# A change to a kernel

A Trainium2 kernel in Tile. Each change is traced through the code before it is run; then its result is given, and at the end why.

## The inputs

From the reference program:

~~~python
D_MODEL = 1024
BATCH = 1
SEQ = 512
DEPTH = 1
D_MIX = D_MODEL
CONV_W = D_MIX // 4
LRU_W = (D_MIX - CONV_W) // 2
GLA_V = D_MIX - CONV_W - LRU_W
CONV_K = 31
LRU_CONV_K = 4
LRU_BLOCKS = 6
LRU_BW = LRU_W // LRU_BLOCKS
LRU_C = 8.0
GLA_HEADS = 4
GLA_DV = GLA_V // GLA_HEADS
GLA_DK = GLA_DV // 2
GLA_RANK = 16
GLA_TAU = 16.0
GLA_CHUNK = 64
IN_WIDTH = 2 * CONV_W + 2 * LRU_W + 2 * GLA_HEADS * GLA_DK + GLA_V + GLA_RANK + GLA_V
N_GROUPS = 4
EXPERTS_PER_GROUP = 4
TOP_K = 2
D_EXPERT = D_MODEL // 2
EPS = 1e-6
kernel_name = "hybrid_conv_rglru_gla_hmoe_adaln"
~~~

The reference program's inputs, by name, type and shape:

~~~text
x: float32 [1, 512, 1024]
c: float32 [1, 1024]
w_ada: float32 [1, 1024, 6144]
b_ada: float32 [1, 6144]
g_mix: float32 [1, 1024]
w_in: float32 [1, 1024, 2448]
conv_dw_w: float32 [1, 31, 256]
conv_dw_b: float32 [1, 256]
conv_ln_g: float32 [1, 256]
conv_ln_b: float32 [1, 256]
lru_conv_w: float32 [1, 4, 384]
lru_conv_b: float32 [1, 384]
lru_w_a: float32 [1, 6, 64, 64]
lru_b_a: float32 [1, 384]
lru_w_i: float32 [1, 6, 64, 64]
lru_b_i: float32 [1, 384]
lru_lam: float32 [1, 384]
gla_w_gate: float32 [1, 16, 192]
gla_b_gate: float32 [1, 192]
gla_norm_g: float32 [1, 384]
w_out: float32 [1, 1024, 1024]
g_ffn: float32 [1, 1024]
w_route_group: float32 [1, 1024, 4]
b_route_group: float32 [1, 4]
w_route_expert: float32 [1, 4, 1024, 4]
b_route_expert: float32 [1, 4, 4]
w_gate: float32 [1, 4, 4, 1024, 512]
w_up: float32 [1, 4, 4, 1024, 512]
w_down: float32 [1, 4, 4, 512, 1024]
g_final: float32 [1024]
~~~

## The kernel

This version passes the check below. Parts that the changes do not touch are left out, as marked.

~~~python
from contextlib import ExitStack
import concourse.bass as bass
import concourse.tile as tile
from concourse import mybir
from concourse.masks import make_identity
from concourse._compat import with_exitstack
F32 = mybir.dt.float32
F32R = mybir.dt.float32r
BF16 = mybir.dt.bfloat16
U32 = mybir.dt.uint32
AF = mybir.ActivationFunctionType
ALU = mybir.AluOpType
AX = mybir.AxisListType
PSUM = bass.MemoryType.PSUM
P = 128
D = 1024
T = 512
NT = T // P
KD = D // P
NE = 16
DE = 512
KE = DE // P
EPS = 1e-6
CHUNK = 64
NCH = T // CHUNK
NH = 4
DK = 48
DV = 96
TAU = 16.0
CONV_K = 31
PADIDX = 4096.0
AHEAD = 3
HELD = 13
# ... lines 34 to 41 left out
):
# ... lines 43 to 51 left out
    h2_dram = nc.dram_tensor("h2_rows", (T, D), F32, kind="Internal").ap()
    xo_dram = nc.dram_tensor("xo_rows", (T, D), F32, kind="Internal").ap()
    mod_dram = nc.dram_tensor("mod_rows", (4, D), F32, kind="Internal").ap()
    const = ctx.enter_context(tc.tile_pool(name="const", bufs=1))
    psum = ctx.enter_context(tc.tile_pool(name="psum", bufs=1, space=PSUM))
    def pbank(tag, bufs, name):
        return psum.tile([P, 512], F32, tag=tag, bufs=bufs, name=name)
    def big(name):
        return pbank("pz", 6, name)
    def small(name):
        return pbank("ps", 2, name)
    def mm3(ps, lh, ll, rh, rl, start, stop):
        nc.tensor.matmul(ps, lh, rh, start=start, stop=False)
        nc.tensor.matmul(ps, lh, rl, start=False, stop=False)
        nc.tensor.matmul(ps, ll, rh, start=False, stop=stop)
    def split(hi, lo, src):
        nc.scalar.copy(hi, src)
        return nc.vector.tensor_tensor(lo, src, hi.bitcast(F32), ALU.subtract)
    ident = const.tile([P, P], F32, name="ident")
    make_identity(nc, ident)
    ones = const.tile([P, P], F32, name="ones")
    nc.vector.memset(ones, 1.0)
    zeros = const.tile([P, 7 * 16], F32, name="zeros")
    nc.vector.memset(zeros, 0.0)
    mhalf = const.tile([P, 4], F32, name="mhalf")
    nc.vector.memset(mhalf, -0.5)
    posm = const.tile([P, NT, NE], F32, name="posm")
    wtab = const.tile([P, NT, NE, 3], BF16, name="wtab")
    ptab = const.tile([P, NT, 2], BF16, name="ptab")
    iota1 = const.tile([P, P], F32, name="iota1")
    neg = const.tile([P, 4], F32, name="neg")
    utri = const.tile([P, P], BF16, name="utri")
    onesb = const.tile([P, P], BF16, name="onesb")
    sidx = const.tile([P, NE], U32, name="sidx")
    swt = const.tile([P, NE], F32, name="swt")
    ltok = const.tile([P, 2], F32, name="ltok")
    cntmax = const.tile([1, 1], mybir.dt.int32, name="cntmax")
    def rstd_of(dst, src, n):
        nc.vector.tensor_scalar(dst, src, 1.0 / n, EPS, ALU.mult, ALU.add)
        return nc.gpsimd.tensor_tensor(dst, dst, mhalf[:, 0:dst.shape[1]], ALU.pow)
    def onehot(pool, po, name):
        oh = pool.tile([P, NT, P], BF16, tag="ohs", name=f"ohs{name}")
        nc.vector.tensor_tensor(oh, iota1[:, None, :].broadcast_to((P, NT, P)),
                                po[:, :, None].broadcast_to((P, NT, P)), ALU.is_equal)
        return oh
    def slot_rows(hots, si, name):
        ptb = small(f"ptb{name}")
        for j, oh in enumerate(hots):
            for i in range(NT):
                for v in range(2):
                    nc.tensor.matmul(ptb[:, j:j + 1], oh[:, i, :], ptab[:, i, v:v + 1], start=(i + v == 0),
                                     stop=(i == NT - 1 and v == 1))
        return nc.vector.tensor_scalar(si, ptb[:, 0:len(hots)], PADIDX, None, ALU.add)
    def slot_weights(hots, tabs, sw, name):
        pwt = small(f"pwt{name}")
        for j, (oh, ta) in enumerate(zip(hots, tabs)):
            for i in range(NT):
                nc.tensor.matmul(pwt[:, j * 3:j * 3 + 3], oh[:, i, :], ta[:, i, :], start=(i == 0), stop=(i == NT - 1))
        nc.vector.tensor_reduce(sw, pwt[:, 0:3 * len(hots)].rearrange("p (e v) -> p e v", v=3), axis=AX.X, op=ALU.add)
    fs = ctx.enter_context(ExitStack())
    lts = ctx.enter_context(ExitStack())
    gs = ctx.enter_context(ExitStack())
    es = ctx.enter_context(ExitStack())
    ls_ = ctx.enter_context(ExitStack())
    rings = []
    def add_ring(n, name, side="right"):
        pool = ctx.enter_context(tc.tile_pool(name=name, bufs=n, side=side, reuse_waits="tile"))
        rings.extend([pool] * n)
        return pool
    front = fs.enter_context(tc.tile_pool(name="front", bufs=1))
    wrp = gs.enter_context(tc.tile_pool(name="wrp", bufs=4, side="right"))
    hp = gs.enter_context(tc.tile_pool(name="hp", bufs=1, side="right"))
    early = es.enter_context(tc.tile_pool(name="early", bufs=1, side="right"))
    cs = early.tile([P, KD], F32, name="cs")
    nc.sync.dma_start(cs, c[0].rearrange("(p k) -> p k", k=KD))
    xin = []
    for i in range(NT):
        t = early.tile([P, D], F32, name=f"xin{i}", tag="xin", bufs=4)
        nc.sync.dma_start(t, x[i * P:(i + 1) * P, :])
        xin.append(t)
    gmr = hp.tile([8, P], F32, name="gmr")
    nc.gpsimd.dma_start(gmr, g_mix[0].rearrange("(k p) -> k p", p=P))
    hth = hp.tile([P, KD, T], F32R, name="hth")
    htl = hp.tile([P, KD, T], F32R, name="htl")
    vt = hp.tile([P, P], F32, name="vt")
    a1 = hp.tile([P, KD], F32, name="a1")
    sh1 = hp.tile([P, KD], F32, name="sh1")
    ca32 = hp.tile([P, KD, 32], F32, name="ca32")
    ca = early.tile([P, KD], F32, name="ca")
    nc.scalar.activation(ca, cs, AF.Silu)
    nc.vector.tensor_copy(ca32, ca[:, :, None].broadcast_to((P, KD, 32)))
    pv = small("pv")
    nc.tensor.transpose(pv[:, :8], gmr, ident[:8, :8])
    gmix = hp.tile([P, KD], F32, name="gmix")
    nc.vector.tensor_copy(gmix, pv[:, :8])
    xT = early.tile([P, KD, T], F32, name="xT")
    ss = early.tile([P, NT], F32, name="ss")
    rs = early.tile([P, NT], F32, name="rs")
    def ada_load(c0, n):
        wa = early.tile([P, KD, 2, 256], F32, tag="wa", bufs=3, name=f"wa{c0}")
        for s in range(2):
            nc.sync.dma_start(wa[:, :, s, 0:n],
                              w_ada[:, s * D + c0:s * D + c0 + n].rearrange("(p k) n -> p k n", k=KD))
        brow = early.tile([1, 2, 256], F32, tag="brow", bufs=2, name=f"brow{c0}")
        nc.sync.dma_start(brow[:, :, 0:n],
                          b_ada[:, 0:2 * D].rearrange("o (s n) -> o s n", s=2)[:, :, c0:c0 + n])
        return c0, n, wa, brow
    def ada_first(c0, n, wa, brow):
        pa = small(f"paa{c0}")
        for k in range(0, KD, 2):
            for q in range(4):
                nc.tensor.matmul(pa[32 * q:32 * q + 32, 0:n], ca32[:, k + q % 2, :], wa[:, k + q % 2, q // 2, 0:n],
                                 start=(k == 0), stop=(k == KD - 2 and q % 2 == 1))
        for q in (0, 2):
            nc.tensor.matmul(pa[32 * q:32 * q + 32, 0:n], ones[0:1, 0:32], brow[0:1, q // 2, 0:n],
                             start=False, stop=True)
        sa = early.tile([P, 256], F32, tag="sa", bufs=2, name=f"sa{c0}")
        nc.scalar.copy(sa[:, 0:n], pa[:, 0:n])
        pt = small(f"pat{c0}")
        m = n // P
        for h in range(m):
            nc.tensor.transpose(pt[:, h * P:(h + 1) * P], sa[:, h * P:(h + 1) * P], ident)
        sb = early.tile([P, 2, 4], F32, tag="sb", bufs=2, name=f"sb{c0}")[:, 0:m, :]
        nc.vector.tensor_copy(sb, pt[:, 0:n].rearrange("p (h q r) -> p h q r", h=m, r=32)[:, :, :, 0])
        ks = slice(c0 // P, c0 // P + m)
        nc.vector.tensor_tensor(sh1[:, ks], sb[:, :, 0], sb[:, :, 1], ALU.add)
        nc.vector.tensor_tensor(a1[:, ks], sb[:, :, 2], sb[:, :, 3], ALU.add)
        nc.vector.scalar_tensor_tensor(a1[:, ks], a1[:, ks], 1.0, gmix[:, ks], ALU.add, ALU.mult)
    def h_chunks(c0, n):
        for k in range(c0 // P, (c0 + n) // P):
            hf = early.tile([P, T], F32, tag="hf", bufs=2, name=f"hf{k}")
            nc.vector.tensor_scalar(hf, xT[:, k, :], a1[:, k:k + 1], sh1[:, k:k + 1], ALU.mult, ALU.add)
            made = split(hth[:, k, :], htl[:, k, :], hf)
        return made
    ahead = [ada_load(0, 128)]
    for i in range(NT):
        junk = early.tile([P, D], BF16, tag="junk", bufs=1, name=f"junk{i}")
        nc.scalar.activation(junk, xin[i], AF.Square, accum_out=ss[:, i:i + 1])
        normed = rstd_of(rs[:, i:i + 1], ss[:, i:i + 1], D)
        nc.vector.tensor_scalar_mul(xin[i], xin[i], rs[:, i:i + 1])
        if i == NT - 1:
            ada_first(*ahead[0])
        for hf in range(2):
            pt = big(f"pxt{i}{hf}")
            for kk in range(4):
                k = hf * 4 + kk
                nc.tensor.transpose(pt[:, kk * P:(kk + 1) * P], xin[i][:, k * P:(k + 1) * P], ident)
            copy = nc.vector.tensor_copy if hf else nc.scalar.copy
            copy(xT[:, hf * 4:hf * 4 + 4, i * P:(i + 1) * P], pt.rearrange("p (k t) -> p k t", k=4))
    def load_cols(raw, w, kk, cols):
        off = 0
        for s, n in cols:
            nc.sync.dma_start(raw[:, :, off:off + n],
                              w[kk * 256:(kk + 1) * 256, s:s + n].rearrange("(k p) n -> p k n", p=P))
            off += n
    def split_heads(hi, lo, src, last):
        n = src.shape[1] // DK
        hv = hi.rearrange("p (h q) -> p h q", q=64)
        lv = lo.rearrange("p (h q) -> p h q", q=64)
        sv = src[:, 0:n * DK].rearrange("p (h q) -> p h q", q=DK)
        zv = zeros.rearrange("p (h q) -> p h q", q=16)
        z = 1 if last is not None else 0
        with tc.issue_after(normed.ins):
            nc.gpsimd.tensor_copy(hv[:, z:, DK:], zv[:, 0:n - z])
            nc.gpsimd.tensor_copy(lv[:, z:, DK:], zv[:, 0:n - z])
        split(hv[:, :, 0:DK], lv[:, :, 0:DK], sv)
        if last is not None:
            split(hv[:, 0, DK:], lv[:, 0, DK:], last)
    taps = []
    def steps(name, cols, n, units=(), ntap=0, padded=False):
        raw = None
        for kd in range(KD):
            if kd % 2 == 0:
                raw = wrp.tile([P, 2, 384], F32, tag="wr", bufs=3, name=f"raw_{name}{kd}")
                load_cols(raw, w_in, kd // 2, cols)
            hi = wrp.tile([P, 384], F32R, tag="wh", name=f"hi_{name}{kd}")
            lo = wrp.tile([P, 384], F32R, tag="wl", name=f"lo_{name}{kd}")
            if padded:
                split_heads(hi[:, :n], lo[:, :n], raw[:, kd % 2, 0:NH * DK], None)
            else:
                split(hi[:, :n], lo[:, :n], raw[:, kd % 2, :n])
            yield kd, hi, lo
            for u in units[len(units) * kd // KD:len(units) * (kd + 1) // KD]:
                u()
            for _ in range(ntap):
                if taps:
                    taps.pop(0)()
    def group_cm(name, cols, nt, **kw):
        ps = [big(f"pz_{name}{i}") for i in range(nt)]
        for kd, hi, lo in steps(name, cols, nt * P, **kw):
            for i in range(nt):
                mm3(ps[i], hi[:, i * P:(i + 1) * P], lo[:, i * P:(i + 1) * P],
                    hth[:, kd, :], htl[:, kd, :], kd == 0, kd == KD - 1)
        return ps
    def group_tm(name, cols, n, **kw):
        ps = [big(f"pz_{name}{i}") for i in range(NT)]
        for kd, hi, lo in steps(name, cols, n, **kw):
            for i in range(NT):
                mm3(ps[i][:, :n], hth[:, kd, i * P:(i + 1) * P], htl[:, kd, i * P:(i + 1) * P],
                    hi[:, :n], lo[:, :n], kd == 0, kd == KD - 1)
        return ps
    def load_first(kk):
        rc = early.tile([P, 2, 512], F32, tag="rc", bufs=2, name=f"rc{kk}")
        load_cols(rc, w_in, kk, [(0, 512)])
        rq = early.tile([P, 2, 208], F32, tag="rq", bufs=2, name=f"rq{kk}")
        load_cols(rq, w_in, kk, [(1280, NH * DK), (2048, 16)])
        return rc, rq
    pcv = [big(f"pz_cv{i}") for i in range(4)]
    pq = [big(f"pz_q{i}") for i in range(2)]
    made = h_chunks(0, 128)
    firsts = [load_first(0)]
    ahead.extend([ada_load(128, 128), ada_load(256, 256)])
    for kd in range(KD):
        if kd % 2 == 0:
            rc, rq = firsts.pop(0)
        hi = early.tile([P, 512], F32R, tag="ch", bufs=3, name=f"hi_cv{kd}")
        lo = early.tile([P, 512], F32R, tag="cl", bufs=3, name=f"lo_cv{kd}")
        hq = early.tile([P, 256], F32R, tag="qh", bufs=3, name=f"hi_q{kd}")
        lq = early.tile([P, 256], F32R, tag="ql", bufs=3, name=f"lo_q{kd}")
        with tc.issue_after(made.ins if kd else normed.ins):
            split(hi, lo, rc[:, kd % 2, :])
        with tc.issue_after(made.ins):
            split_heads(hq, lq, rq[:, kd % 2, 0:NH * DK], rq[:, kd % 2, NH * DK:])
        if kd == 0:
            ada_first(*ahead[1])
            h_chunks(128, 128)
        for i in range(4):
            mm3(pcv[i], hi[:, i * P:(i + 1) * P], lo[:, i * P:(i + 1) * P],
                hth[:, kd, :], htl[:, kd, :], kd == 0, kd == KD - 1)
        if kd in (1, 2, 4):
            n = kd // 2 + 2
            firsts.append(load_first(n - 1))
            if n < 4:
                ahead.append(ada_load(n * 256, 256))
            ada_first(*ahead[n])
            h_chunks(*ahead[n][:2])
        for i in range(2):
            mm3(pq[i], hq[:, i * P:(i + 1) * P], lq[:, i * P:(i + 1) * P],
                hth[:, kd, :], htl[:, kd, :], kd == 0, kd == KD - 1)
    vecs = hp.tile([P, P], F32, name="vecs")
    nc.vector.memset(vecs, 0.0)
    R_CW, R_CB, R_LG, R_LB = 0, 62, 64, 66
    R_LCW, R_LCB, R_BA, R_BI, R_LAM, R_GB = 68, 80, 83, 86, 89, 92
    nc.sync.dma_start(vecs[R_CW:R_CW + 62], conv_dw_w[0].rearrange("t (h p) -> (t h) p", p=P))
    nc.sync.dma_start(vecs[R_CB:R_CB + 2], conv_dw_b[0].rearrange("(k p) -> k p", p=P))
    nc.sync.dma_start(
        vecs[R_GB:R_GB + 2].rearrange("r (a q) -> r a q", q=64)[:, :, 0:DK],
        gla_b_gate[0].rearrange("(r a q) -> r a q", a=2, q=DK))
    for r, n, v in ((R_LG, 2, conv_ln_g), (R_LB, 2, conv_ln_b),
                    (R_LCB, 3, lru_conv_b), (R_BA, 3, lru_b_a), (R_BI, 3, lru_b_i), (R_LAM, 3, lru_lam)):
        nc.sync.dma_start(vecs[r:r + n], v[0].rearrange("(k p) -> k p", p=P))
    nc.sync.dma_start(vecs[R_LCW:R_LCW + 12], lru_conv_w[0].rearrange("t (h p) -> (t h) p", p=P))
    pv2 = small("pv2")
    nc.tensor.transpose(pv2[:, :94], vecs[:94, :], ident[:94, :94])
    nc.vector.tensor_copy(vt[:, :94], pv2[:, :94])
    gbn = hp.tile([P, 2], F32, name="gbn")
    nc.vector.tensor_scalar(gbn, vt[:, R_GB:R_GB + 2], -1.0, None, ALU.mult)
    wgp = hp.tile([P, 2 * P], F32, name="wgp")
    with tc.issue_after(normed.ins):
        nc.gpsimd.memset(wgp, 0.0)
    nc.sync.dma_start(wgp[48:64, :].rearrange("r (h q) -> r h q", q=64)[:, :, 0:DK],
                      gla_w_gate[0].rearrange("r (h q) -> r h q", q=DK))
    gnb = hp.tile([P, NH * DV], F32, name="gnb")
    bda = hp.tile([P, 3, P], F32, name="bda")
    bdi = hp.tile([P, 3, P], F32, name="bdi")
    with tc.issue_after(normed.ins):
        nc.gpsimd.memset(bda, 0.0)
        nc.gpsimd.memset(bdi, 0.0)
    for s in range(2):
        nc.sync.dma_start(bda[s * 64:s * 64 + 64, :, s * 64:s * 64 + 64],
                          lru_w_a[0].rearrange("(i s) a b -> s a i b", s=2)[s])
        nc.sync.dma_start(bdi[s * 64:s * 64 + 64, :, s * 64:s * 64 + 64],
                          lru_w_i[0].rearrange("(i s) a b -> s a i b", s=2)[s])
    io = early.tile([P, P], mybir.dt.int32, name="io")
    with tc.issue_after(normed.ins):
        nc.gpsimd.iota(io, pattern=[[1, P]], base=1, channel_multiplier=0)
        nc.gpsimd.tensor_copy(iota1, io)
        pio = early.tile([P, 1], mybir.dt.int32, name="pio")
        nc.gpsimd.iota(pio, pattern=[[0, 1]], base=0, channel_multiplier=1)
        tio = early.tile([P, NT], mybir.dt.int32, name="tio")
        nc.gpsimd.iota(tio, pattern=[[P, NT]], base=-int(PADIDX), channel_multiplier=0)
        nc.gpsimd.tensor_copy(ptab[:, :, 0], pio.broadcast_to((P, NT)))
        nc.gpsimd.tensor_copy(ptab[:, :, 1], tio)
        nc.gpsimd.tensor_scalar(neg, iota1[:, 0:4], 8.0, None, ALU.subtract)
        nc.gpsimd.memset(utri, 1.0)
        nc.gpsimd.affine_select(out=utri, in_=utri, pattern=[[1, P]], compare_op=ALU.is_ge, fill=0.0,
                                base=-1, channel_multiplier=-1)
        nc.gpsimd.memset(onesb, 1.0)
    es.close()
    mid = gs.enter_context(tc.tile_pool(name="mid", bufs=1, side="right", reuse_waits="tile"))
    tmp = gs.enter_context(tc.tile_pool(name="tmp", bufs=2, side="right", reuse_waits="tile"))
    gla = ls_.enter_context(tc.tile_pool(name="gla", bufs=1, side="right", reuse_waits="tile"))
    wbp = ls_.enter_context(tc.tile_pool(name="wbp", bufs=2, side="right", reuse_waits="tile"))
    def t512(name, tag="t", bufs=8):
        return tmp.tile([P, T], F32, tag=tag, bufs=bufs, name=name)
    pab = {}
    def ada_second(j, k):
        col = 2 * D + j * 2048
        if k == 0:
            pab[j] = big(f"pab{j}")
        wa = wbp.tile([P, 2048], F32, tag="wb", name=f"wb{j}{k}")
        nc.sync.dma_start(wa, w_ada[:, col:col + 2048].rearrange("(p k) n -> p k n", k=KD)[:, k, :])
        for q in range(4):
            nc.tensor.matmul(pab[j][32 * q:32 * q + 32, :], ca32[:, k, :], wa[:, q * 512:(q + 1) * 512],
                             start=(k == 0), stop=False)
        if k == KD - 1:
            brow = wbp.tile([1, 2048], F32, tag="wb", name=f"browb{j}")
            nc.sync.dma_start(brow, b_ada[:, col:col + 2048])
            for q in range(4):
                nc.tensor.matmul(pab[j][32 * q:32 * q + 32, :], ones[0:1, 0:32],
                                 brow[0:1, q * 512:(q + 1) * 512], start=False, stop=True)
            sa = wbp.tile([P, 512], F32, tag="wb", name=f"sab{j}")
            nc.scalar.copy(sa, pab[j])
            nc.sync.dma_start(mod_dram.rearrange("(j r) (h n) -> j (r h) n", j=2, h=2)[j], sa[0:P:32, :])
    def ada_units(js):
        return [lambda j=j, k=k: ada_second(j, k) for j, k in js]
    def mixed(*lists):
        keyed = [((n + 0.5) / len(l), m, u) for m, l in enumerate(lists) for n, u in enumerate(l)]
        return [u for _, _, u in sorted(keyed, key=lambda q: q[:2])]
    zq = [t512(f"zq{p}") for p in range(2)]
    for p in range(2):
        nc.scalar.copy(zq[p], pq[p])
    upad = mid.tile([P, 2, CONV_K - 1 + T], F32, name="upad")
    nc.vector.memset(upad[:, :, 0:CONV_K - 1], 0.0)
    cacc = mid.tile([P, 2, T], F32, name="cacc")
    for h in range(2):
        sg = t512(f"sg{h}")
        last_act = nc.scalar.activation(sg, pcv[2 + h], AF.Sigmoid)
        nc.vector.tensor_tensor(upad[:, h, CONV_K - 1:], pcv[h], sg, ALU.mult)
    def tap(h, t):
        r = R_CW + 2 * t + h
        w = vt[:, r:r + 1]
        if t == 0:
            nc.vector.tensor_scalar(cacc[:, h, :], upad[:, h, 0:T], w, vt[:, R_CB + h:R_CB + h + 1],
                                    ALU.mult, ALU.add)
        else:
            nc.vector.scalar_tensor_tensor(cacc[:, h, :], upad[:, h, t:t + T], w, cacc[:, h, :],
                                           ALU.mult, ALU.add)
    taps.extend([lambda h=h, t=t: tap(h, t) for t in range(CONV_K) for h in range(2)])
    scanm = gla.tile([P, T], F32, name="scanm")
    nc.gpsimd.memset(scanm, 1.0)
    nc.gpsimd.memset(scanm.rearrange("p (n c) -> p n c", c=CHUNK)[:, :, 0:1], 0.0)
    at = [gla.tile([P, T], F32, name=f"at{h}") for h in range(NH)]
    bt = [gla.tile([P, NCH, DV], F32, name=f"bt{h}") for h in range(NH)]
    kdt = [[gla.tile([P, NT, P], F32, name=f"kdt{p}{o}") for o in range(2)] for p in range(2)]
    dec = [gla.tile([P, NCH], F32, name=f"dec{p}") for p in range(2)]
    nb = [gla.tile([P, T], F32, name=f"nb{p}") for p in range(2)]
    df = [gla.tile([P, T], F32, name=f"df{p}") for p in range(2)]
    vs = gla.tile([P, NT, NH * DV], F32, name="vs")
    cmask = gla.tile([P, CHUNK], U32, name="cmask")
    cm32 = gla.tile([P, CHUNK], F32, name="cm32")
    nc.gpsimd.memset(cm32, 1.0)
    for hf in range(2):
        nc.gpsimd.affine_select(out=cm32[hf * 64:hf * 64 + 64, :], in_=cm32[hf * 64:hf * 64 + 64, :],
                                pattern=[[1, CHUNK]], compare_op=ALU.is_ge, fill=0.0, base=0,
                                channel_multiplier=-1)
    nc.gpsimd.tensor_copy(cmask, cm32)
    cl = mid.tile([P, 3], F32, name="cl")
    ncl = mid.tile([P, 3], F32, name="ncl")
    lam = vt[:, R_LAM:R_LAM + 3]
    sp = [mid.tile([P, 3], F32, name=f"sp{i}") for i in range(4)]
    ge, gm, cum = {}, {}, {}
    acts = [last_act]
    def act(out, in_, func, **kw):
        with tc.issue_after(acts[-1].ins):
            acts.append(nc.scalar.activation(out, in_, func, **kw))
    def gate1(p):
        pg = small(f"pg{p}")
        nc.tensor.matmul(pg, wgp[:, p * P:(p + 1) * P], zq[0], start=True, stop=True)
        ge[p] = t512(f"lge{p}")
        nc.scalar.activation(ge[p], pg, AF.Abs, bias=vt[:, R_GB + p:R_GB + p + 1])
        gm[p] = t512(f"lgm{p}")
        nc.scalar.activation(gm[p], pg, AF.Relu, bias=gbn[:, p:p + 1], scale=-1.0)
    def gate2(p):
        act(ge[p], ge[p], AF.Exp, scale=-1.0)
    def lam1():
        nc.scalar.activation(sp[0], lam, AF.Abs)
        act(sp[0], sp[0], AF.Exp, scale=-1.0)
        nc.vector.tensor_scalar(sp[1], sp[0], 1.0, None, ALU.add)
    def gate3(p):
        act(ge[p], ge[p], AF.Ln, bias=ones[:, 0:1])
    def lam2():
        act(sp[2], sp[1], AF.Ln)
        nc.vector.tensor_scalar(sp[1], sp[1], 1.0, None, ALU.subtract)
        nc.vector.tensor_scalar(sp[3], sp[1], 0.0, None, ALU.is_equal)
        nc.vector.tensor_tensor(sp[1], sp[1], sp[3], ALU.add)
        nc.vector.tensor_tensor(sp[2], sp[2], sp[3], ALU.add)
        nc.vector.reciprocal(sp[1], sp[1])
        nc.vector.tensor_tensor(sp[2], sp[2], sp[1], ALU.mult)
        nc.vector.tensor_tensor(sp[2], sp[2], sp[0], ALU.mult)
        nc.vector.tensor_scalar(sp[1], lam, -1.0, 0.0, ALU.mult, ALU.max)
        nc.vector.tensor_tensor(sp[2], sp[2], sp[1], ALU.add)
        nc.vector.tensor_scalar(cl, sp[2], -8.0, None, ALU.mult)
        nc.vector.tensor_scalar(ncl, sp[2], 8.0, None, ALU.mult)
    def gate4(p):
        nc.vector.scalar_tensor_tensor(gm[p], gm[p], -1.0, ge[p], ALU.mult, ALU.subtract)
        cum[p] = t512(f"cum{p}")
        nc.vector.tensor_tensor_scan(cum[p], scanm, gm[p], 0.0, ALU.mult, ALU.add)
    def gate5(p):
        eb = t512(f"eb{p}")
        act(eb, cum[p], AF.Exp, scale=1.0 / TAU)
        for a in range(2):
            r = slice(a * 64, a * 64 + 64)
            nc.vector.scalar_tensor_tensor(at[2 * p + a][r, :], zq[p][r, :], DK ** -0.5, eb[r, :],
                                           ALU.mult, ALU.mult)
    def gate6(p):
        cv = cum[p].rearrange("p (n c) -> p n c", c=CHUNK)
        act(dec[p], cv[:, :, CHUNK - 1], AF.Exp, scale=1.0 / TAU)
        act(nb[p], cum[p], AF.Exp, scale=-1.0 / TAU)
        nc.vector.tensor_tensor(df[p].rearrange("p (n c) -> p n c", c=CHUNK),
                                cv[:, :, CHUNK - 1:CHUNK].broadcast_to((P, NCH, CHUNK)), cv, ALU.subtract)
        act(df[p], df[p], AF.Exp, scale=1.0 / TAU)
    both = range(2)
    gates = [lambda p=p: gate1(p) for p in both] + [lambda p=p: gate2(p) for p in both] + [lam1] \
        + [lambda p=p: gate3(p) for p in both] + [lam2] \
        + [lambda p=p, g=g: g(p) for p in both for g in (gate4, gate5, gate6)]
    pz = group_cm("lx", [(512, 384)], 3, ntap=2, units=mixed(gates, ada_units([(0, k) for k in range(4)])))
    xps, xb = [], [gla.tile([P, T], F32, name=f"xb{i}") for i in range(3)]
    ra = [gla.tile([P, T], F32, name=f"ra{i}") for i in range(3)]
    th = [gla.tile([P, T], F32, name=f"th{i}") for i in range(3)]
    hl = [mid.tile([P, T], F32, name=f"hl{i}") for i in range(3)]
    for i in range(3):
        xp = tmp.tile([P, 3 + T], F32, tag="xp", bufs=3, name=f"xp{i}")
        nc.gpsimd.memset(xp[:, 0:3], 0.0)
        nc.scalar.copy(xp[:, 3:], pz[i])
        xps.append(xp)
    def lru_tap(i, t):
        r = R_LCW + 3 * t + i
        w = vt[:, r:r + 1]
        if t == 0:
            nc.vector.tensor_scalar(xb[i], xps[i][:, 0:T], w, vt[:, R_LCB + i:R_LCB + i + 1], ALU.mult, ALU.add)
        else:
            nc.vector.scalar_tensor_tensor(xb[i], xps[i][:, t:t + T], w, xb[i], ALU.mult, ALU.add)
    def lru_gates(i):
        pr = small(f"pr{i}")
        nc.tensor.matmul(pr, bda[:, i, :], xb[i], start=True, stop=True)
        act(ra[i], pr, AF.Sigmoid, bias=vt[:, R_BA + i:R_BA + i + 1])
        pi = small(f"pi{i}")
        nc.tensor.matmul(pi, bdi[:, i, :], xb[i], start=True, stop=True)
        ig = t512(f"ig{i}")
        act(ig, pi, AF.Sigmoid, bias=vt[:, R_BI + i:R_BI + i + 1])
        nc.vector.tensor_tensor(xb[i], ig, xb[i], ALU.mult)
# ... lines 494 to 498 left out
    for p in range(2):
        kin.append(t512(f"kin{p}"))
        nc.vector.tensor_tensor(kin[p], pz[p], nb[p], ALU.mult)
        nc.vector.tensor_tensor(df[p], pz[p], df[p], ALU.mult)
    def gla_k(p):
        pk = small(f"pk{p}")
        for i in range(NT):
            nc.tensor.transpose(pk[:, i * P:(i + 1) * P], df[p][:, i * P:(i + 1) * P], ident)
        for o in range(2):
            own, oth = slice(o * 64, o * 64 + 64), slice((1 - o) * 64, (1 - o) * 64 + 64)
            nc.scalar.copy(kdt[p][o][own], pk[own, :].rearrange("p (i c) -> p i c", c=P))
            nc.gpsimd.memset(kdt[p][o][oth], 0.0)
# ... lines 511 to 525 left out
    def lru_decay(i):
        act(th[i], ra[i], AF.Tanh, scale=ncl[:, i:i + 1])
        act(ra[i], ra[i], AF.Exp, scale=cl[:, i:i + 1])
        nc.scalar.activation(hl[i], ra[i], AF.Square)
        nc.vector.scalar_tensor_tensor(th[i], hl[i], 1.0, th[i], ALU.add, ALU.mult)
# ... lines 531 to 536 left out
    def gla_v(h):
        a = h % 2
        ro = slice((1 - a) * 64, (1 - a) * 64 + 64)
        for pp in range(2):
            nc.scalar.copy(bt[h][ro, pp::2, :], vs[pp * 64:pp * 64 + 64, :, h * DV:(h + 1) * DV])
        nc.gpsimd.memset(bt[h][a * 64:a * 64 + 64, 0, :], 0.0)
# ... lines 543 to 558 left out
    on = mid.tile([P, NT, NH * DV], F32, name="on")
    nc.sync.dma_start(gnb, gla_norm_g[0].rearrange("(o g) -> o g", o=1).broadcast_to((P, NH * DV)))
    def gla_out(i):
# ... lines 562 to 568 left out
        oss = tmp.tile([P, NH], F32, tag="oss", name=f"oss{i}")
# ... lines 570 to 575 left out
    def lru_scan(i):
        act(th[i], th[i], AF.Sqrt)
        nc.vector.tensor_tensor(xb[i], xb[i], th[i], ALU.mult)
        nc.vector.tensor_tensor_scan(hl[i], ra[i], xb[i], 0.0, ALU.mult, ALU.add)
# ... lines 580 to 588 left out
    modp = ctx.enter_context(tc.tile_pool(name="modp", bufs=4, reuse_waits="tile"))
    ring0 = add_ring(4, "ring0", side="left")
    mix = lts.enter_context(tc.tile_pool(name="mix", bufs=1, reuse_waits="tile"))
    mth = mix.tile([P, KD, T], F32R, name="mth")
    mtl = mix.tile([P, KD, T], F32R, name="mtl")
# ... lines 594 to 598 left out
    for kk in order:
        rawo[kk] = ring0.tile([P, 2, D], F32, tag="raw", name=f"raw_o{kk}")
        nc.sync.dma_start(rawo[kk], w_out[kk * 256:(kk + 1) * 256].rearrange("(k p) n -> p k n", p=P))
    def row_tile(name):
        return modp.tile([P, D], F32, tag="row", name=name)
    def bcast(dst, row):
        nc.sync.dma_start(dst, row.rearrange("(o n) -> o n", o=1).broadcast_to((P, D)))
    wr = front.tile([P, KD, 32], F32, name="wr")
    nc.gpsimd.memset(wr, 0.0)
    br = front.tile([1, 20], F32, name="br")
    gt1, a2, gffn, sh2 = (row_tile(n) for n in ("gt1", "a2", "gffn", "sh2"))
    sh2r = front.tile([KD, P], F32, name="sh2r")
    sh2c = front.tile([P, KD], F32, name="sh2c")
    lgc = front.tile([P, 20], F32, name="lgc")
# ... lines 613 to 625 left out
    def mod_logits():
        psh = small("psh")
        nc.tensor.transpose(psh[:, 0:KD], sh2r, ident[:KD, :KD])
        nc.vector.tensor_copy(sh2c, psh[:, 0:KD])
        plc = small("plc")
        for k in range(KD):
            nc.tensor.matmul(plc[0:1, 0:20], sh2c[:, k:k + 1], wr[:, k, 0:20], start=(k == 0), stop=(k == KD - 1))
        nc.vector.tensor_tensor(br, plc[0:1, 0:20], br, ALU.add)
        plb = small("plb")
        nc.tensor.matmul(plb[:, 0:20], ones[0:1, :], br, start=True, stop=True)
        nc.vector.tensor_copy(lgc, plb[:, 0:20])
    o256 = mid.tile([P, P], F32, name="o256")
    nc.gpsimd.memset(o256, 1.0 / 256.0)
    crs = mid.tile([P, NT], F32, name="crs")
    ln = {}
    def ln_mean():
        pm = small("pm")
        for h in range(2):
            nc.tensor.matmul(pm, o256, cacc[:, h, :], start=(h == 0), stop=(h == 1))
        for h in range(2):
            nc.vector.tensor_tensor(cacc[:, h, :], cacc[:, h, :], pm, ALU.subtract)
            ln[h] = t512(f"csq{h}")
            nc.scalar.activation(ln[h], cacc[:, h, :], AF.Square)
# ... lines 649 to 661 left out
    def ln_out(h):
        nc.vector.tensor_tensor(cacc[:, h, :], cacc[:, h, :], ln["r"], ALU.mult)
        cu = t512(f"cu{h}")
        act(cu, cacc[:, h, :], AF.Silu, scale=vt[:, R_LG + h:R_LG + h + 1],
            bias=vt[:, R_LB + h:R_LB + h + 1])
        split(mth[:, h, :], mtl[:, h, :], cu)
    def lru_out(i):
        nc.vector.tensor_tensor(ge[i], ge[i], hl[i], ALU.mult)
        split(mth[:, 2 + i, :], mtl[:, 2 + i, :], ge[i])
# ... lines 671 to 673 left out
    for i in range(NT):
        sog = tmp.tile([P, NH * DV], F32, tag="sog", bufs=2, name=f"sog{i}")
        act(sog, pz[i][:, :NH * DV], AF.Silu)
        nc.vector.tensor_tensor(on[:, i, :], on[:, i, :], sog, ALU.mult)
    def og_out(i):
        pt = small(f"pot{i}")
        for cch in range(3):
            nc.tensor.transpose(pt[:, cch * P:(cch + 1) * P], on[:, i, cch * P:(cch + 1) * P], ident)
        split(mth[:, 5:8, i * P:(i + 1) * P], mtl[:, 5:8, i * P:(i + 1) * P],
              pt[:, :3 * P].rearrange("p (k t) -> p k t", k=3))
    wop = lts.enter_context(tc.tile_pool(name="wop", bufs=3, reuse_waits="tile"))
    def w_half(pool, name, col, bufs):
        for kk in order:
            for k in range(2):
                hi = pool.tile([P, 512], F32R, tag="wh", bufs=bufs, name=f"hi_o{name}{kk}{k}")
                lo = pool.tile([P, 512], F32R, tag="wl", bufs=bufs, name=f"lo_o{name}{kk}{k}")
                split(hi, lo, rawo[kk][:, k, col:col + 512])
                yield kk * 2 + k, hi, lo
    ps0 = [big(f"py0{i}") for i in range(NT)]
    first, final = 2, KD - 1
    for n, (kd, hi, lo) in enumerate(w_half(wop, "0", 0, 3)):
# ... lines 695 to 700 left out
    late = lts.enter_context(tc.tile_pool(name="late", bufs=1, reuse_waits="tile"))
    xt = [late.tile([P, D], F32, name=f"xt{i}") for i in range(NT)]
# ... lines 703 to 705 left out
    def yres(i, half, ps):
        t = late.tile([P, 512], F32, tag="yr", bufs=1, name=f"yr{half}{i}")
        cs_ = slice(half * 512, half * 512 + 512)
        nc.vector.tensor_tensor(t, ps, gt1[:, cs_], ALU.mult)
        nc.vector.tensor_tensor(xt[i][:, cs_], xt[i][:, cs_], t, ALU.add)
    sel = late.tile([P, 20], F32, name="sel")
# ... lines 712 to 714 left out
    lg = front.tile([P, NT, 20], F32, name="lg")
    ss2 = late.tile([P, NT], F32, name="ss2")
    xas = [late.tile([P, D], F32, name=f"xa{i}") for i in range(NT)]
    pls = {}
    def route_half(i, hf):
# ... lines 720 to 726 left out
        h2t = late.tile([P, 4, P], F32, tag="h2t", bufs=2, name=f"h2t_{i}{hf}")
# ... lines 728 to 731 left out
        pls[i, hf] = late.tile([P, P], F32, tag=f"pls{hf}", bufs=1 if hf else NT, name=f"pls{i}{hf}")
        nc.scalar.copy(pls[i, hf], pl[:, 0:P])
    def project(tiles, units=()):
        py = {i: big(f"py1{i}") for i in tiles}
        units, held = list(units), []
        for n, step in enumerate(w_half(wop, f"1{tiles[0]}", 512, 3)):
            held.append(step)
            if KD - 3 <= n < KD - 1:
                continue
# ... lines 741 to 748 left out
    def route(i):
        route_half(i, 1)
        nc.sync.dma_start(xo_dram[i * P:(i + 1) * P, :], xt[i])
        junk = late.tile([P, D], BF16, tag="junk2", bufs=1, name=f"junk2{i}")
        nc.scalar.activation(junk, xt[i], AF.Square, accum_out=ss2[:, i:i + 1])
        rstd_of(ss2[:, i:i + 1], ss2[:, i:i + 1], D)
        pl2 = small(f"pl2{i}")
        for hf in range(2):
            nc.tensor.matmul(pl2[:, 0:20], pls[i, hf], sel, start=(hf == 0), stop=(hf == 1))
        nc.vector.scalar_tensor_tensor(lg[:, i, :], pl2[:, 0:20], ss2[:, i:i + 1], lgc, ALU.mult, ALU.add)
    def rows(i):
        xa = xas[i]
        nc.vector.scalar_tensor_tensor(xa, xa, ss2[:, i:i + 1], sh2, ALU.mult, ALU.add)
        nc.sync.dma_start(h2_dram[i * P:(i + 1) * P, :], xa)
    for i in range(NT):
        yres(i, 0, ps0[i])
    py = project((0, 1))
    for i in range(2):
        yres(i, 1, py[i])
    py = project((2, 3), [lambda i=i: [route_half(n, 0) for n in (i, i + 1)] for i in (0, 2)]
                 + [lambda i=i: route(i) for i in (0, 1)])
# ... lines 770 to 786 left out
    mw = ctx.enter_context(tc.tile_pool(name="mw", bufs=3, reuse_waits="tile"))
    hpool = ctx.enter_context(tc.tile_pool(name="hot", bufs=4, reuse_waits="tile"))
    rts = ctx.enter_context(ExitStack())
    def scatter(y, si):
        nc.gpsimd.indirect_dma_start(out=xo_dram, out_offset=bass.IndirectOffsetOnAxis(ap=si, axis=0),
                                     in_=y, in_offset=None, bounds_check=T - 1, oob_is_err=False,
                                     compute_op=ALU.add)
    rt = rts.enter_context(tc.tile_pool(name="rt", bufs=1, reuse_waits="tile"))
    def r_(shape, name, dt=F32):
        return rt.tile(shape, dt, name=name)
# ... lines 797 to 799 left out
        def wide(t):
            return t.unsqueeze(dims).broadcast_to(shape)
# ... lines 802 to 834 left out
    def gather(e):
        g = gat[e % 3]
        nc.gpsimd.indirect_dma_start(out=g, out_offset=None, in_=h2_dram,
                                     in_offset=bass.IndirectOffsetOnAxis(ap=sidx[:, e:e + 1], axis=0),
                                     bounds_check=T - 1, oob_is_err=False)
        return g
    hots, placed = [], []
    for e in range(2):
        hots.append(onehot(hpool, posm[:, :, e], f"{e}"))
        placed.append(slot_rows(hots[e:], sidx[:, e:e + 1], f"{e}"))
        gather(e)
    pc = small("pcnt")
# ... lines 847 to 878 left out
    def pair_onehot(e):
        pair_hots[e] = [onehot(hpool, posm[:, :, n], f"{n}") for n in (e, e + 1)]
    def pair_slots(e):
        hots = pair_hots.pop(e)
        slot_rows(hots, sidx[:, e:e + 2], f"{e}")
        slot_weights(hots, [wtab[:, :, n, :] for n in (e, e + 1)], swt[:, e:e + 2], f"{e}")
# ... lines 885 to 888 left out
    for e in range(NE + 1):
        for w, ex, k in ((w_gate, e, KD), (w_up, e, KD), (w_down, e - 1, KE)):
            if 0 <= ex < NE:
                chunks.extend((w[ex], k, s, f"{'gud'[(w_gate, w_up, w_down).index(w)]}{ex}{s}") for s in range(2))
    raws = {}
    nring = len(rings)
    loads = []
    def after(d, other):
        tc.add_manual_dep(d.ins, other.ins.name, mybir.DependencyInfo(
            mybir.DependencyClass.Sync, mybir.DependencyReason.DATA), reason="few at a time")
    def load_chunk(i, *first):
        if i >= len(chunks):
            return
        src, k, s, name = chunks[i]
        raw = rings[i % nring].tile([P, k // 2, 4096 // k], F32, tag="raw", name=f"raw_{name}")
        d = nc.sync.dma_start(raw, src.rearrange("(k p) n -> p k n", p=P)[:, s * (k // 2):(s + 1) * (k // 2), :])
        if len(loads) >= AHEAD:
            after(d, loads[-AHEAD])
        for other in first:
            after(d, other)
        loads.append(d)
        raws[i] = raw
    for i in range(HELD):
# ... lines 912 to 914 left out
    def split_quarter(i, s):
# ... lines 916 to 921 left out
        hi = mw.tile([P, k // 4, 4096 // k], F32R, tag="mh", name=f"mh_{chunks[i][3]}{s}")
        lo = mw.tile([P, k // 4, 4096 // k], F32R, tag="ml", name=f"ml_{chunks[i][3]}{s}")
# ... lines 924 to 931 left out
    with tc.If(most > P):
        with tc.tile_pool(name="ov", bufs=1) as ov:
            with tc.For_i(0, NE, 1) as e:
                pe_ = ov.tile([P, NT], F32, name="ov_pos")
                te = ov.tile([P, NT, 3], BF16, name="ov_tab")
                nc.vector.tensor_copy(pe_, posm[:, :, bass.ds(e, 1)].rearrange("p i e -> p (i e)"))
                nc.vector.tensor_copy(te, wtab[:, :, bass.ds(e, 1), :].rearrange("p i e v -> p (i e) v"))
                def weights(w, k, name):
                    t = ov.tile([P, k, 4096 // k], F32, tag="ov_w", name=name)
                    nc.sync.dma_start(t, w[bass.ds(e, 1)].rearrange("e (k p) n -> p (e k) n", p=P))
                    return t
                for b in range(1, NT):
                    nc.vector.tensor_scalar(pe_, pe_, float(P), None, ALU.subtract)
                    si = ov.tile([P, 1], U32, tag="ov_si", name=f"ov_si{b}")
                    sw = ov.tile([P, 1], F32, tag="ov_sw", name=f"ov_sw{b}")
# ... lines 947 to 949 left out
                    g = ov.tile([P, D], F32, tag="ov_g", name=f"ov_g{b}")
# ... lines 951 to 954 left out
                    gx = ov.tile([P, KD, P], F32, tag="ov_x", name=f"ov_x{b}")
# ... lines 956 to 966 left out
                    sa = ov.tile([P, DE], F32, tag="ov_sa", name=f"ov_sa{b}")
                    nc.scalar.activation(sa, pa, AF.Silu)
                    hid = ov.tile([P, KE, P], F32, tag="ov_hid", name=f"ov_hid{b}")
# ... lines 970 to 973 left out
                    ht = ov.tile([P, KE, P], F32, tag="ov_ht", name=f"ov_ht{b}")
                    nc.vector.tensor_copy(ht, pt.rearrange("p (k t) -> p k t", k=KE))
                    y = ov.tile([P, D], F32, tag="ov_y", name=f"ov_y{b}")
# ... lines 977 to 985 left out
    with ExitStack() as ms:
        me = ms.enter_context(tc.tile_pool(name="me", bufs=2, reuse_waits="tile"))
        used, shared = [0], [None]
        def quarters():
            for _ in range(2):
                with tc.issue_after(warmed.ins):
                    pair = [split_quarter(used[0], s) for s in range(2)]
                yield from pair
                used[0] += 1
        def xtrans(e, g):
            xh = me.tile([P, KD, P], F32R, tag="xh", name=f"xh{e}")
            xl = me.tile([P, KD, P], F32R, tag="xl", name=f"xl{e}")
            for hf in range(2):
                pt = small(f"pgt{e}{hf}")
                for kk in range(4):
                    k = hf * 4 + kk
                    nc.tensor.transpose(pt[:, kk * P:(kk + 1) * P], g[:, k * P:(k + 1) * P], ident)
                split(xh[:, hf * 4:hf * 4 + 4, :], xl[:, hf * 4:hf * 4 + 4, :],
                                pt.rearrange("p (k t) -> p k t", k=4))
            return xh, xl
        def proj(ps, xs, name):
            xh, xl = xs
            for s, (hi, lo) in enumerate(quarters()):
                for kk in range(2):
                    k = s * 2 + kk
                    mm3(ps, xh[:, k, :], xl[:, k, :], hi[:, kk, :], lo[:, kk, :], k == 0, k == KD - 1)
        def hid_t(e, hid):
            pt = small(f"pht{e}")
            for k in range(KE):
                nc.tensor.transpose(pt[:, k * P:(k + 1) * P], hid[:, k, :], ident)
            pt = pt.rearrange("p (k t) -> p k t", k=KE)
            hh = me.tile([P, KE - 1, P], F32R, tag="hh", bufs=2, name=f"hh{e}")
            hlo = me.tile([P, KE - 1, P], F32R, tag="hlo", bufs=1, name=f"hlo{e}")
            shared[0] = nc.scalar.copy(hh, pt[:, 0:KE - 1, :])
            nc.vector.tensor_tensor(hlo, pt[:, 0:KE - 1, :], hh.bitcast(F32), ALU.subtract)
            ht = me.tile([P, P], F32, tag="ht", bufs=1, name=f"ht{e}")
            nc.scalar.copy(ht, pt[:, KE - 1, :])
            return hh, hlo, ht
# ... lines 1024 to 1026 left out
            def half(k, hi, lo, hf):
                cols = slice(hf * 512, hf * 512 + 512)
                if lo is None:
                    nc.tensor.matmul(ps[hf], ht, hi[:, 0, cols], start=False, stop=True)
                else:
                    mm3(ps[hf], hh[:, k, :], hlo[:, k, :], hi[:, 0, cols], lo[:, 0, cols], k == 0, False)
# ... lines 1033 to 1042 left out
        def whole(e, hs):
            *_, ps = down(e, hs)
            load_chunk(used[0] - 1 + nring)
            scatter(scaled(e, ps), sidx[:, e:e + 1])
        def scaled(e, ps):
            y = me.tile([P, D], F32, tag="ye", bufs=3, name=f"ye{e}")
            for hf in range(2):
                cols = slice(hf * 512, hf * 512 + 512)
                nc.vector.tensor_tensor(y[:, cols], ps[hf], gt2[:, cols], ALU.mult)
            return y
        warm = me.tile([P, 1], F32, tag="s3", name="warm")
# ... lines 1054 to 1058 left out
        for e in range(NE):
# ... lines 1060 to 1078 left out
            sa = me.tile([P, DE], F32, tag="sact", bufs=1, name=f"sact{e}")
            nc.scalar.activation(sa, pa, AF.Silu)
            prev = me.tile([P, KE, P], F32, tag="hid", bufs=1, name=f"hid{e}")
# ... lines 1082 to 1084 left out
        def slot(dt, name):
            free[0] += 1
            return rings[(free[0] - 1) % nring].tile([P, 2, D], dt, tag="raw", name=name)
        nc.vector.tensor_copy(ltok, sidx[:, NE - 2:NE])
        def onehot_back(e, dt, tag):
            oh = me.tile([P, T], dt, tag=tag, name=f"oht{e}")
            for i in range(NT):
                nc.vector.tensor_scalar(oh[:, i * P:(i + 1) * P], iota1, float(i * P - 1),
                                        ltok[:, e - NE + 2:e - NE + 3], ALU.add, ALU.is_equal)
            return oh
# ... lines 1095 to 1102 left out
        def in_parts(name):
            return slot(F32R, name)
        def part(t, y, hf):
            cols = slice(hf * 512, hf * 512 + 512)
            split(t[:, 0, cols], t[:, 1, cols], y[:, cols])
# ... lines 1108 to 1111 left out
        for i in range(NT):
            xo.append(slot(F32, f"xo{i}"))
            nc.sync.dma_start(xo[i][:, 0, :], xo_dram[i * P:(i + 1) * P, :])
        gfin = slot(F32, "gfin")[:, 0, :]
        bcast(gfin, g_final)
        pf = {}
        def back(i, hf, oh, t, start):
            if start:
                pf[i, hf] = (small if hf and i < 2 else big)(f"pf{i}{hf}")
            for n in range(2):
                nc.tensor.matmul(pf[i, hf], oh[:, i * P:(i + 1) * P], t[:, n, hf * 512:hf * 512 + 512],
                                 start=(start and n == 0), stop=(not start and n == 1))
        y15 = me.tile([P, D], F32, tag="ye", bufs=3, name="ye15")
        sq = me.tile([P, NT, 2], F32, tag="s3", name="sq")
        rn = me.tile([P, NT], F32, tag="rn", bufs=1, name="rn")
        def half15(hf, ps):
            cols = slice(hf * 512, hf * 512 + 512)
            nc.vector.tensor_tensor(y15[:, cols], ps, gt2[:, cols], ALU.mult)
            part(p15, y15, hf)
        def back_add(i, hf):
            back(i, hf, oh15, p15, False)
            cols = slice(hf * 512, hf * 512 + 512)
            xi = xo[i][:, 0, cols]
            nc.vector.tensor_tensor(xi, xi, pf[i, hf], ALU.add)
            nc.scalar.activation(xo[i][:, 1, cols], xi, AF.Square, scale=D ** -0.5, accum_out=sq[:, i, hf:hf + 1])
        def norm(i):
            r = rn[:, i:i + 1]
            nc.vector.scalar_tensor_tensor(r, sq[:, i, 1:2], EPS, sq[:, i, 0:1], ALU.add, ALU.add)
            nc.gpsimd.tensor_tensor(r, r, mhalf[:, 0:1], ALU.pow)
        def finish(i):
            for cols in ((slice(0, 512), slice(512, D)) if i == NT - 1 else (slice(0, D),)):
                nc.vector.scalar_tensor_tensor(xo[i][:, 1, cols], xo[i][:, 0, cols], rn[:, i:i + 1], gfin[:, cols],
                                               ALU.mult, ALU.mult)
                nc.sync.dma_start(out[i * P:(i + 1) * P, cols], xo[i][:, 1, cols])
# ... lines 1146 to 1165 left out
_INS = [
# ... lines 1167 to 1171 left out
_OUTS = [((1, 512, 1024), "float32")]
def kernel(**inputs):
# ... lines 1174 to 1180 left out
    for name in _INS:
        a = _np.ascontiguousarray(inputs[name])
        arrays[f"in_{name}_dram"] = a
        args.append(nc.dram_tensor(f"in_{name}_dram", a.shape, _mybir.dt.from_np(a.dtype), kind="ExternalInput").ap())
    for i, (shape, dtype) in enumerate(_OUTS):
        dt = _mybir.dt.from_np(_np.dtype(dtype))
        args.append(nc.dram_tensor(f"out_{i}_dram", shape, dt, kind="ExternalOutput").ap())
# ... lines 1188 to 1192 left out
~~~

## The check

Each version is built for the chip and then run in the instruction-level simulator with its race detector on. The run must end, and the outputs must be finite and agree with the reference within bounds. A version can fail by a data race, a semaphore race, a deadlock, NaN or inf, wrong values, a read of memory that it has not written, or a refusal by the build. The simulator fills memory that was never written with NaN and refuses most reads of bytes that still belong to an earlier tile. Tile gives a tile its slot at its first write; tiles of one tag take their slots in the order in which the code first writes them, while other ready work may be reordered; a deadlock over slots is found when the kernel is built. The race detector takes semaphore waits and drains, with what follows from them, as order. Queue order serves between TensorE's matmuls and transposes, except in the row-tile case below; on another engine it does not order a compute instruction's write after an earlier compute instruction's read, whatever the distance. It also counts as data races, when nothing orders them, two engines on one PSUM bank and 32-partition quadrant, reads included; two matmuls from different row tiles of one tiling mode into one bank and quadrant; and two Pool instructions in which different Q7 cores both read or both write the same 16 partitions, the cores being counted from each operand's start partition. A wait on an engine's compute instruction covers its earlier compute instructions. Most reads of SBUF or PSUM bytes last written under another tensor's name are refused, padding included.

## Change 1, to the kernel above

~~~diff
--- before.py
+++ after.py
@@ -260,7 +260,7 @@
     pq = [big(f"pz_q{i}") for i in range(2)]
     made = h_chunks(0, 128)
     firsts = [load_first(0)]
-    ahead.extend([ada_load(128, 128), ada_load(256, 256)])
+    ahead.extend([ada_load(c0, P) for c0 in (128, 256, 384)])
     for kd in range(KD):
         if kd % 2 == 0:
             rc, rq = firsts.pop(0)
@@ -279,15 +279,18 @@
             mm3(pcv[i], hi[:, i * P:(i + 1) * P], lo[:, i * P:(i + 1) * P],
                 hth[:, kd, :], htl[:, kd, :], kd == 0, kd == KD - 1)
         if kd in (1, 2, 4):
-            n = kd // 2 + 2
-            firsts.append(load_first(n - 1))
-            if n < 4:
-                ahead.append(ada_load(n * 256, 256))
-            ada_first(*ahead[n])
-            h_chunks(*ahead[n][:2])
+            n = kd // 2 + 1
+            firsts.append(load_first(n))
+            if n < 3:
+                ahead.append(ada_load((n + 1) * 256, 256))
+            ada_first(*ahead[n + 2])
+            h_chunks(*ahead[n + 2][:2])
         for i in range(2):
             mm3(pq[i], hq[:, i * P:(i + 1) * P], lq[:, i * P:(i + 1) * P],
                 hth[:, kd, :], htl[:, kd, :], kd == 0, kd == KD - 1)
+        if kd == 0:
+            ada_first(*ahead[2])
+            h_chunks(256, 128)
     vecs = hp.tile([P, P], F32, name="vecs")
     nc.vector.memset(vecs, 0.0)
     R_CW, R_CB, R_LG, R_LB = 0, 62, 64, 66
~~~

### Trace

1. Hunks in order.
 - Hunk 1: `ahead.extend` now calls `ada_load` three times, for c0 = 128, 256, 384, each 128 wide, instead of (128,128) and (256,256). It touches tags `wa` (bufs=3) and `brow` (bufs=2), and the SP DMA queue.
 - Hunk 2, block `kd in (1, 2, 4)`: `n` is one lower, `load_first(n)` replaces `load_first(n - 1)`, the guard is `n < 3`, the loaded column is `(n + 1) * 256`, and the index is `ahead[n + 2]`. It touches tags `rc`, `rq`, `wa`, `brow`, `sa`, `sb`, `ps` and `hf`, and slices of `sh1`, `a1`, `hth`, `htl`.
 - Hunk 3: at kd = 0, after the `pq` products, `ada_first(*ahead[2])` and `h_chunks(256, 128)`. Same tags, but for `rc` and `rq`.

2. List contents. After the extend, `ahead` is 0:(0,128), 1:(128,128), 2:(256,128), 3:(384,128).
 - kd=0: `ada_first(*ahead[1])`, `h_chunks(128, 128)`, then, after `pq`, `ahead[2]` and `h_chunks(256, 128)`.
 - kd=1: n = 0+1 = 1, 1 < 3, so `ada_load(512, 256)` becomes entry 4; entry 3 is used, columns 384 to 511.
 - kd=2: n = 2, `ada_load(768, 256)` becomes entry 5; entry 4 is used, columns 512 to 767.
 - kd=4: n = 2+1 = 3, nothing is appended; entry 5 is used, columns 768 to 1023.
 All of 0..1023 is covered once, and every index exists when it is used.

3. Is any `hth[:, kd, :]` read before the code writes it? `h_chunks` runs `range(c0 // P, (c0 + n) // P)`. k=0 comes from `made = h_chunks(0, 128)`, k=1 from the middle of trip 0, k=2 from the end of trip 0, k=3 from trip 1, k=4,5 from trip 2 and k=6,7 from trip 4. The reads are at trip kd, in `mm3`. k=2 is read at trip 2, k=3 at trip 3, k=4 at trip 4 and k=6 at trip 6. Each write precedes its first read in the code, so the tracked dependency is read-after-write on the right data.

4. `firsts`: trip 0 pops chunk 0. Trip 1 appends `load_first(1)`, trip 2 pops it and appends `load_first(2)`, trip 4 pops that and appends `load_first(3)`, trip 6 pops it. The arguments 1, 2, 3 equal the old n-1 for n = 2, 3, 4. Names and the `rc`/`rq` two-slot turn are as before.

5. `wa` slots, in the order of first writes: wa0 slot 0, wa128 slot 1, wa256 slot 2, wa384 takes wa0's slot, wa512 wa128's, wa768 wa256's. The last reader of wa0 is `ada_first(*ahead[0])`, in the earlier row loop, before the extend. wa128 is last read in trip 0, before trip 1 loads wa512. wa256 is last read at the end of trip 0, before trip 2 loads wa768. Each reuse follows, in the code, the readers it waits for.

6. `brow` slots are tighter: brow0 slot 0, brow128 slot 1, brow256 reuses brow0's, brow384 reuses brow128's. brow384 is first written in the extend, whereas brow128's readers, `nc.tensor.matmul(... brow[0:1, q // 2, 0:n] ...)` in `ada_first(*ahead[1])`, are written later, in trip 0. Can this be a cycle?
 - `ada_first(*ahead[1])` needs wa128 and brow128, whose DMAs stand before brow384's on SP, plus `ca32`, `ones`, `ident`, `gmix`, two `ps` slots, and `sa` and `sb` slots.
 - The `ps` slots before it held `paa0` and `pat0`, freed by the copy into `sa` and the copy into `sb` of the first call. None of that needs a DMA behind brow384.
 - If SP stalls at brow384, what stands behind it is `load_first(1)` and later loads; `rc0` and `rq0` come from `load_first(0)`, ahead of the extend. Nothing that `ada_first(*ahead[1])` needs is among the stalled DMAs.
 - The tag-order rule holds only brow512 behind brow384, and brow512 is needed in trip 2.
 So the wait is met by the PE matmuls of columns 128 to 255: a stall, no cycle.

7. Remaining `brow` turns: brow512 takes brow256's slot, read last at the end of trip 0, loaded in trip 1. brow768 takes brow384's, read last in trip 1, loaded in trip 2. Both readers precede the load in the code. The overwriting DMA comes after the PE reads because Tile waits on the release, which depends on every accessor.

8. Do the `tc.issue_after` edges close a loop with the new work? `made` is the result of `h_chunks(0, 128)`; the new calls discard their return value, so `made` stays that instruction. The edges for trip 0 and later splits point to `normed` and to `made`, both of which depend only on `xT`, `a1[:, 0:1]` and `sh1[:, 0:1]`. Neither depends on brow384 or columns 256 and up.

9. Shapes with n=128: m=1, `pt[:, 0:128]`, `sb[:, 0:1, :]`, `ks` = slice(2,3) for c0=256 and slice(3,4) for 384. `sa[:, 0:128]` is written, and the transpose reads `sa[:, 0:128]` only. `sb` reads stay in the written row. `wa[:, :, s, 0:128]` and `brow[:, :, 0:128]` are written, and read only as `0:n`, so the unwritten upper half is never touched. `w_ada[:, s * D + 384:s * D + 512]` lies inside the 2D range.

10. PSUM: `pcv` and `pq` hold six `pz` banks; `pa` and `pt` use the two `ps` banks. `ada_first` at the end of trip 0 runs between accumulation steps of open `pcv` and `pq` groups. The Trainium skill's PSUM page states that a `first_mm` clears only the bank it writes, by quadrant, so those groups keep their bits. Within `pa`, the four q go to four quadrants, each with its own `start` at k=0, and the bias matmul adds to q=0 and 2 alone. The later `sb` sums combine the q pairs as the code expects.

11. Names: `wa256`, `wa384`, `paa256`, `paa384`, `hf2`, `hf3` each occur once. The pools' tags, shapes and bufs are unchanged, so no space grows. Operands are of kinds already present (the same calls at another column). `hf` with two slots is turned by DVE writes and the ACT and DVE reads in `split`, all tracked.

12. Weighing. No left-out line decides this region. The riskiest new access is the brow384 DMA, issued before brow128's readers in the code; it closes because `ada_first(*ahead[1])` needs only loads standing in front of it. Results are arithmetically the same per column. Remaining doubt is the builder's handling of that early slot wait. The forecast is a pass.

Verdict before the run: it passes the check (chance of passing: 93 in 100).

### Result

The version passed the check.

## Why change 1 passed

A near version read memory that it had not written, or went out of bounds:

~~~text
RuntimeError: Attempt to read data for sbuf tensor hth_107 (id: 27) accessed memory that's uninitialized
~~~

From that version to this one:

~~~diff
--- before.py
+++ after.py
@@ -280,10 +280,10 @@
                 hth[:, kd, :], htl[:, kd, :], kd == 0, kd == KD - 1)
         if kd in (1, 2, 4):
-            n = kd // 2 + 3
-            firsts.append(load_first(n - 2))
-            if n < 5:
-                ahead.append(ada_load((n - 2) * 256, 256))
-            ada_first(*ahead[n])
-            h_chunks(*ahead[n][:2])
+            n = kd // 2 + 1
+            firsts.append(load_first(n))
+            if n < 3:
+                ahead.append(ada_load((n + 1) * 256, 256))
+            ada_first(*ahead[n + 2])
+            h_chunks(*ahead[n + 2][:2])
         for i in range(2):
             mm3(pq[i], hq[:, i * P:(i + 1) * P], lq[:, i * P:(i + 1) * P],
~~~

The easiest place to break is the index arithmetic between `ahead` and the k chunks of `hth`. `h_chunks` writes `hth[:, k, :]`, and in trips 1, 2 and 4 the `pcv` products read `hth[:, kd, :]` before that trip's own `h_chunks` call. After the extend, `ahead` has entries 0 to 3, so entry 4 is the first appended. `n = kd // 2 + 1` gives 1, 2, 3 in trips 1, 2, 4. `ada_load((n + 1) * 256, 256)` then loads 512 and 768, and `ahead[n + 2]` selects 384, 512 and 768. Chunks 3, then 4 and 5, then 6 and 7 are written in trips 1, 2 and 4, each before its read.

The near version had `n = kd // 2 + 3` and `ada_load((n - 2) * 256, 256)`, which loads 256 and 512. `ahead[n]` then picks 384, 256 and 512. Trip 2 rewrites chunks 2 and 3; chunks 4 and 5 come only after the `pcv` products of trip 4 have read `hth[:, 4, :]`, and 6 and 7 never come. That read is likely the one behind "hth_107 ... uninitialized"; the message names the tensor, not the instruction. The deciding rule, that most reads of never-written memory are refused, this one included, is the check's and shows in the message; the order comes from the code.

On a chip. No chip run of this version is shown, and a pass in the simulator leaves that open.

The trace in hindsight. The forecast was right. Steps 2 and 3 decided it: they ran the indices and matched each chunk's write to its first read, the very point on which the near version failed. A statement in step 8 is false. Step 8 says of `normed` and `made` that "both of which depend only on `xT`, `a1[:, 0:1]` and `sh1[:, 0:1]`"; `normed` is the `nc.gpsimd.tensor_tensor` in `rstd_of`, which reads `rs` (made from `ss`) and `mhalf`, none of the three. Its conclusion that no loop closes still holds. Step 6's "holds only brow512 behind brow384" leaves out `brow768`, which follows in the same tag and is needed in trip 4; this changes nothing. The result settles step 12's doubt over the early `brow384` slot wait: the build found no deadlock. No step rested on a left-out line.

To carry over. When a change splits one prefetched load into two and shifts the list index and load offset, run every trip and check that each `hth[:, kd, :]` chunk is written by an earlier call than the trip that reads it, and that the column ranges together cover all chunks.
